# A change to a kernel

A Trainium2 kernel in Tile for eight cores. Each change is traced through the code before it is run; then its result is given, and at the end why.

## The inputs

From the reference program:

~~~python
D_MODEL = 1024
BATCH = 1
SEQ = 1024
DEPTH = 2
DEC_BATCH = 1
DEC_SEQ = 1024
PAST_LEN = 128
HEAD_DIM = 64
A_HEADS = 8
B_HEADS = 8
B_KV_HEADS = 2
A_WIDTH = A_HEADS * HEAD_DIM
B_WIDTH = B_HEADS * HEAD_DIM
B_KV_WIDTH = B_KV_HEADS * HEAD_DIM
MIX_WIDTH = A_WIDTH + B_WIDTH
ATTN_IN = 3 * A_WIDTH + B_WIDTH + 2 * B_KV_WIDTH + MIX_WIDTH
DILATED_PATTERNS = ((128, 1), (512, 4), (2048, 16))
ROPE_THETA = 500000.0
ROPE_DIM = HEAD_DIM // 4
AXIAL_THETA = 10000.0
GRID_W = 64
Q_BLOCK = 128
POOL_WINDOWS = (2, 4, 8, 16)
POOL_GROUPS = 4
POOL_WIDTH = D_MODEL
POOL_GROUP_DIM = POOL_WIDTH // POOL_GROUPS
NORM_EPS = 1e-6
NEG_INF = -1e30
kernel_name = 'hybrid_dilated_axial_pool_encoder'
_drawn_inputs = setup_float32
def setup_float32(seed: int = 0) -> dict:
    key = jax.random.key(0)
    ks = jax.random.split(key, 20)
    n_attn = (DEPTH + 1) // 2
    n_pool = DEPTH // 2
    f32 = jnp.float32
    nrm = lambda k, shp: jax.random.normal(k, shp, f32)
    return {
        'x_prompt': nrm(ks[0], (BATCH, SEQ, D_MODEL)),
        'x_sample': nrm(ks[1], (DEC_BATCH, DEC_SEQ, D_MODEL)),
        'c_prompt': nrm(ks[2], (BATCH, D_MODEL)),
        'c_sample': nrm(ks[3], (DEC_BATCH, D_MODEL)),
        'ada_w': nrm(ks[4], (DEPTH, D_MODEL, 3 * D_MODEL)) * (0.3 * D_MODEL ** -0.5),
        'ada_b': nrm(ks[5], (DEPTH, 3 * D_MODEL)) * 0.01,
        'pre_norm': 1.0 + 0.05 * nrm(ks[6], (DEPTH, D_MODEL)),
        'post_norm': 1.0 + 0.05 * nrm(ks[7], (DEPTH, D_MODEL)),
        'attn_w_in': nrm(ks[8], (n_attn, D_MODEL, ATTN_IN)) * D_MODEL ** -0.5,
        'attn_q_norm': 1.0 + 0.05 * nrm(ks[9], (n_attn, HEAD_DIM)),
        'attn_k_norm': 1.0 + 0.05 * nrm(ks[10], (n_attn, HEAD_DIM)),
        'attn_w_out': nrm(ks[11], (n_attn, MIX_WIDTH, D_MODEL)) * MIX_WIDTH ** -0.5,
        'pool_w_in': nrm(ks[12], (n_pool, D_MODEL, 2 * POOL_WIDTH)) * D_MODEL ** -0.5,
        'pool_w_grp': nrm(ks[13], (n_pool, POOL_GROUPS, POOL_GROUP_DIM, POOL_GROUP_DIM)) * POOL_GROUP_DIM ** -0.5,
        'pool_scale': 1.0 + 0.1 * nrm(ks[14], (n_pool, POOL_WIDTH)),
        'pool_w_out': nrm(ks[15], (n_pool, POOL_WIDTH, D_MODEL)) * POOL_WIDTH ** -0.5,
    }
def setup_float32(seed=0):
    import zlib
    import numpy as np
    out = dict(_drawn_inputs(seed))
    spreads = {}
    factors = {'ada_b': 3.244,
     'pre_norm': 3.012,
     'post_norm': 4.116,
     'attn_q_norm': 8.0,
     'attn_k_norm': 8.0,
     'pool_scale': 3.119}
    for name, (base, spread) in spreads.items():
        noise = np.random.default_rng([zlib.crc32(name.encode()), seed]).standard_normal(out[name].shape)
        drawn = base * np.exp(spread * noise) if base else spread * noise
        out[name] = __import__('jax').numpy.asarray(drawn.astype(out[name].dtype))
    for name, factor in factors.items():
        out[name] = (out[name] * factor).astype(out[name].dtype)
    return out
def setup_inputs():
    return {k: jnp.asarray(v).astype(jnp.bfloat16) for k, v in setup_float32(0).items()}
~~~

## The kernel

This version passes the check below. Parts that the changes do not touch are left out, as marked.

~~~python
import numpy as np
import concourse.bass as bass
from concourse import mybir
F32 = mybir.dt.float32
BF = mybir.dt.bfloat16
H16 = mybir.dt.float16
ACT = mybir.ActivationFunctionType
ALU = mybir.AluOpType
AX = mybir.AxisListType
ET = mybir.EngineType
GROUPS = [list(range(8))]
MESH = ("core_a", "core_b", "hbm")
# ... lines 13 to 20 left out
def _tables():
    t = np.arange(1024, dtype=np.float64)
    T = {}
# ... lines 24 to 62 left out
    on = np.kron(np.eye(2), np.ones((64, 64))) / 64.0
    ond = np.zeros((128, 128))
    ond[0:64] = 1 / 64.0
    ident = np.eye(128)
# ... lines 67 to 69 left out
    T["mh"] = _h(np.concatenate([ident, pa, pbd, dup_i, dup_p, on, ond, np.ones((128, 128)), onesH], 1))
    T["mb"] = _bf(np.concatenate([ident, ident * (-1.0 / 64)], 1))
    p = np.arange(128)[:, None]
    cc = np.arange(256)[None, :]
    nat = (cc - p >= 0) & (cc - p <= 128)
    NEG = -60000.0
    mult = []
    for b in range(2):
        d = 128 * b + p - cc
        mult.append((np.abs(d) <= 64).astype(int) + (d % 4 == 0))
    mult = np.stack(mult, 1)
    lg = np.where(mult == 0, NEG, np.where(mult == 2, np.log(2.0), 0.0))
    mx = np.where(mult == 0, NEG, 0.0)
    nm = np.where(nat, 0.0, NEG)
    T["mk"] = _h(np.concatenate([nm, lg.reshape(128, 512), mx.reshape(128, 512)], 1))
    pc = np.zeros((8, 128, 530))
    for r in range(8):
        tt = 128 * r + np.arange(128)
        for g, w in enumerate((1, 2, 4, 8)):
            cnt = np.clip(tt + w, 0, 1024) - np.clip(tt - w, 0, 1024)
            pc[r, :, 128 * g:128 * g + 128] = 1.0 / cnt
        m = np.ones(16)
        if r == 0:
            m[0:8] = 0
        if r == 7:
            m[8:16] = 0
        pc[r, :, 512:528] = m
        pc[r, :, 528] = 1.0 - r // 4
        pc[r, :, 529] = r // 4
    T["pc"] = _h(pc)
    return T
# ... lines 101 to 107 stand in the diff
        es.enter_context(nc.allow_non_contiguous_dma("small vectors"))
        es.enter_context(nc.allow_low_precision("fp16/bf16 operands"))
        W = es.enter_context(tc.sbuf_pool(name="w", bufs=1))
        PS = es.enter_context(tc.psum_pool(name="ps", bufs=1))
# ... lines 112 to 129 stand in the diff
        wsrc = ins["attn_w_in"][0].rearrange("(k p) n -> p k n", p=128)
        x0 = [W.tile([128, 1024], BF, name=f"x0_{s}") for s in range(2)]
# ... lines 132 to 137 stand in the diff
            src = (ins["x_prompt"] if s == 0 else ins["x_sample"])[0].rearrange("(i p) n -> p i n", p=128)
            def wl(ct, col, n=128, o=0):
                nc.sync.dma_start(out=win[:, :, ct, o:o + n], in_=wsrc[:, :, col:col + n])
            for q in range(4):
                nc.sync.dma_start(out=xb[:, 2 * q:2 * q + 2, :], in_=src[:, 2 * q:2 * q + 2, :])
# ... lines 143 to 175 stand in the diff
        permA, permB, dupI, dupP = (mh[:, 128 * i:128 * i + 128] for i in range(1, 5))
        onesB, onesD, ones = (mh[:, 128 * i:128 * i + 128] for i in range(5, 8))
        onesH = [mh[:, 1024 + 0:1024 + 64]]
        identb = mb[:, 0:128]
        nident = mb[:, 128:256]
        small = W.tile([128, 64], F32, name="small")
        mhalf = small[:, 0:8]
        nc.vector.memset(small[:, 0:8], -0.5)
        epst = small[:, 8:9]
        nc.vector.memset(epst, 1e-6)
        scs = W.tile([128, 8, 2], BF, name="scs")
        tnh = W.tile([128, 8, 2], F32, name="tnh")
        nc.scalar.activation(tnh[:], cT[:], ACT.Tanh, scale=0.5)
        sc2 = W.tile([128, 8, 2], F32, name="sc2")
# ... lines 190 to 211 stand in the diff
        xT = E.tile([128, 8, 1024], H16, name="xT", tag="big2")
        S1 = es.enter_context(tc.sbuf_pool(name="scr", bufs=2))
        def rstd_of(dst, ss, n, rows=128):
            nc.gpsimd.tensor_scalar(out=dst, in0=ss, scalar1=1.0 / 1024, scalar2=1e-6, op0=ALU.mult, op1=ALU.add)
            nc.gpsimd.tensor_tensor(out=dst, in0=dst, in1=mhalf[0:rows, 0:n], op=ALU.pow)
        for i in range(8):
            scr = S1.tile([128, 1024], BF, name="scr")
# ... lines 219 to 225 stand in the diff
                nc.vector.tensor_copy(xT[:, :, 128 * i:128 * i + 128], pt[:])
            else:
                nc.scalar.copy(xT[:, :, 128 * i:128 * i + 128], pt[:])
        pwsrc = ins["pool_w_in"][0].rearrange("(k p) n -> p k n", p=128)
        pwout = E.tile([128, 8, 1024], BF, name="pwout", tag="big0")
        nc.sync.dma_start(out=pwout[:], in_=ins["pool_w_out"][0].rearrange("(k p) n -> p k n", p=128))
        pwinu = E.tile([128, 8, 1024], BF, name="pwinu", tag="big1")
# ... lines 233 to 239 stand in the diff
            nc.vector.tensor_scalar(out=tp[:], in0=m0v[:, lo:lo + 8, 0], scalar1=bias, scalar2=sel[:, 0:1], op0=ALU.add, op1=ALU.mult)
            tq = W.tile([128, 8], F32, name=f"pickq{lo}")
            nc.vector.tensor_scalar(out=tq[:], in0=m0v[:, lo:lo + 8, 1], scalar1=bias, scalar2=sel[:, 1:2], op0=ALU.add, op1=ALU.mult)
            nc.vector.tensor_tensor(out=dst, in0=tp[:], in1=tq[:], op=ALU.add)
        selF = W.tile([128, 2], F32, name="selF")
        nc.vector.tensor_copy(selF[:], sel)
        sel = selF[:]
        zcol = W.tile([128, 2], F32, name="zcol")
        nc.vector.memset(zcol[:, 0:1], 0.0)
        nc.vector.memset(zcol[:, 1:2], 1.0)
        pick(sh0[:], 0, zcol[:, 0:1])
        pick(a0[:], 8, zcol[:, 1:2])
        nc.vector.tensor_tensor(out=a0[:], in0=a0[:], in1=vecs[:, 0, :], op=ALU.mult)
        hT = E.tile([128, 8, 1024], H16, name="hT", tag="big3")
        for k in range(8):
            nc.vector.tensor_scalar(out=hT[:, k, :], in0=xT[:, k, :], scalar1=a0[:, k:k + 1], scalar2=sh0[:, k:k + 1],
# ... lines 256 to 262 stand in the diff
                for k in range(8):
                    nc.tensor.matmul(o[:, 512 * hf:512 * hf + 512], lhsT=win[:, k, ct, :], rhs=hT[:, k, 512 * hf:512 * hf + 512],
                                     start=(k == 0), stop=(k == 7))
            return o
        gs = W.tile([128, 2], F32, name="gs")
        nc.vector.tensor_scalar(out=gs[:, 0:1], in0=gn[:, 0:1], scalar1=0.125, scalar2=None, op0=ALU.mult)
        nc.vector.tensor_copy(gs[:, 1:2], gn[:, 1:2])
# ... lines 270 to 447 stand in the diff
            nc.vector.tensor_copy(y[g][:, 1:8, 0:8], y[g][:, 0:7, 128:136])
            nc.vector.tensor_copy(y[g][:, 0:7, 136:144], y[g][:, 1:8, 8:16])
# ... lines 450 to 456 stand in the diff
                    st = pst(f"stB{h}{k}{hf}")
                    nc.tensor.matmul(st[:], lhsT=kBa[:, 128 * k:128 * k + 128], rhs=qBa[h][:, 512 * hf:512 * hf + 512], start=True, stop=True)
# ... lines 459 to 492 stand in the diff
                        lo, hi, c0 = nat_range(i)
                        n = hi - lo
                        nc.tensor.matmul(st[:, q, c0:c0 + n], lhsT=ident, rhs=maskN[:, c0:c0 + n], start=True, stop=False, skip_group_check=True)
                        nc.tensor.matmul(st[:, q, c0:c0 + n], lhsT=kAa[h][:, 128 * i:128 * i + 128], rhs=qAa[h][:, lo:hi], start=False, stop=True, skip_group_check=True)
# ... lines 497 to 503 stand in the diff
                pf, sf = p[:].rearrange("p a b -> p (a b)"), st[:].rearrange("p a b -> p (a b)")
                nc.scalar.activation(pf[:, lo_:hi_], sf[:, lo_:hi_], ACT.Exp)
                for q in range(2):
                    if u < 4:
                        i = 2 * u + q
                        lo, hi, c0 = nat_range(i)
                        for bank in range(2):
                            a, b = max(lo, 512 * bank), min(hi, 512 * bank + 512)
                            if a < b:
                                pv(o[:, a:b], vnA[h][:, i, :], p[:, q, c0 + a - lo:c0 + b - lo], bank)
                    else:
# ... lines 515 to 549 stand in the diff
            c = cnt[0]
            cnt[0] += 2
            scr = S1.tile([128, 1024], BF, name="scr")
            nc.scalar.activation(scr[0:rows, :], m[0:rows, :], ACT.Square, accum_out=stat[0:rows, c:c + 1])
            rstd_of(stat[0:rows, c + 1:c + 2], stat[0:rows, c:c + 1], 1, rows)
            t = S2.tile([128, 1024], F32, name="rest")
            nc.vector.scalar_tensor_tensor(out=t[0:rows, :], in0=m[0:rows, :], scalar=stat[0:rows, c + 1:c + 2], in1=gb, op0=ALU.mult, op1=ALU.mult)
            nc.vector.tensor_tensor(out=xout, in0=t[0:rows, :], in1=xin, op=ALU.add)
        def norm1(x1, rows, nm):
            c = cnt[0]
            cnt[0] += 2
            scr = S1.tile([128, 1024], BF, name="scr")
            nc.scalar.activation(scr[0:rows, :], x1, ACT.Square, accum_out=stat[0:rows, c:c + 1])
            rstd_of(stat[0:rows, c + 1:c + 2], stat[0:rows, c:c + 1], 1, rows)
            xo = R.tile([128, 1024], H16, name="xn1" + nm)
            nc.vector.tensor_scalar(out=xo[0:rows, :], in0=x1, scalar1=stat[0:rows, c + 1:c + 2], scalar2=None, op0=ALU.mult)
            return xo
        hT1 = [R.tile([128, 8, NT], H16, name=f"hT1_{s}") for s in range(2)]
        mH = po("mH")
        yh = R.tile([128, 8, 64], BF, name="yh")
# ... lines 570 to 574 left out
        for hf in range(2):
            for kt in range(8):
                nc.tensor.matmul(mH[0:64, 512 * hf:512 * hf + 512], lhsT=yh[:, kt, :], rhs=wout[:, kt, 512 * hf:512 * hf + 512],
                                 start=(kt == 0), stop=(kt == 7))
        x1h = R.tile([64, 1024], F32, name="x1h")
        residual(mH, 64, GbH[:], x0h[:], x1h[:], "h")
        xnh = norm1(x1h[:], 64, "h")
        ph = pst("ph", (128, 8, 64), H16)
        for k in range(8):
            nc.tensor.transpose(ph[:, k, :], xnh[0:64, 128 * k:128 * k + 128], ident[0:64, 0:64])
        for s in range(2):
            for e, c0 in ((0, 0), (8, 136)):
                th_ = S2.tile([128, 8, 8], F32, name="thh")
                nc.vector.tensor_tensor(out=th_[:], in0=ph[:, :, 48 * s + e:48 * s + e + 8], in1=a1[:, s, :].unsqueeze(2).to_broadcast([128, 8, 8]), op=ALU.mult)
                nc.vector.tensor_tensor(out=hT1[s][:, :, c0:c0 + 8], in0=th_[:], in1=s1[:, s, :].unsqueeze(2).to_broadcast([128, 8, 8]), op=ALU.add)
        x1 = [R.tile([128, 1024], F32, name=f"x1_{s}") for s in range(2)]
        for s in range(2):
# ... lines 592 to 599 left out
            pt = pst(f"pt1{s}", (128, 8, 128), H16)
# ... lines 601 to 609 left out
        fin = [E.tile([128, 8, 1024], BF, name=f"fin{s}", tag=("big3", "big1")[s]) for s in range(1)]
        for s in range(2):
# ... lines 612 to 622 left out
            og = po(f"og{s}")
# ... lines 624 to 627 left out
            th = S2.tile([128, 1024], BF, name="th")
# ... lines 629 to 658 left out
            if s:
                fin.append(E.tile([128, 8, 1024], BF, name="fin1", tag="big1"))
            fo = R.tile([128, 1024], BF, name=f"fo{s}")
            residual(m, 128, Gb[:, 1, s, :], x1[s][:], fo[:], f"f{s}")
            with tc.collective(replica_groups=GROUPS, shared_outs=[fin[s][:]], sems=1) as cc:
                inc = cc.remote_dma_broadcast_einops(fin[s][:], fo[:], remote_sem=cc.sems[0], repeat="R p n -> S p R n")
                cc.wait_inc(cc.sems[0], inc, acquire=[fin[s][:]])
            nc.sync.dma_start(out=outs[s][0].rearrange("(r p) n -> p r n", p=128), in_=fin[s][:])
~~~

## The check

Each version is built for the chip and then run in the instruction-level simulator with its race detector on. The run must end, and the outputs must be finite and agree with the reference within bounds. A version can fail by a data race, a semaphore race, a deadlock, NaN or inf, wrong values, a read of memory that it has not written, or a refusal by the build. The simulator fills memory that was never written with NaN and refuses most reads of bytes that still belong to an earlier tile. Tile gives a tile its slot at its first write; tiles of one tag take their slots in the order in which the code first writes them, while other ready work may be reordered; a deadlock over slots is found when the kernel is built.

## Change 1, to the kernel above

~~~diff
--- before.py
+++ after.py
@@ -101,7 +101,6 @@
 def kernel(tc, ins, outs):
     nc = tc.nc
     T = {k: nc.inline_tensor(v, name="tb_" + k) for k, v in _tables().items()}
-    pid = nc.partition_id(engines=[ET.SP])
     import contextlib
     es = contextlib.ExitStack()
     with es:
@@ -112,18 +111,17 @@
         def po(name):
             return PS.tile([128, 1024], F32, name=name, tag="o", bufs=2)
         def pst(name, shape=(128, 512), dt=F32):
-            return PS.tile(list(shape), dt, name=name, tag="st", bufs=4)
+            return PS.tile(list(shape), dt, name=name, tag="st", bufs=2)
+        def pmx(name, shape=(128, 512), dt=F32):
+            return PS.tile(list(shape), dt, name=name, tag="mx", bufs=2)
         cT = W.tile([128, 8, 2], BF, name="cT")
         nc.sync.dma_start(out=cT[:, :, 0], in_=ins["c_prompt"][0].rearrange("(p k) -> p k", k=8))
         nc.sync.dma_start(out=cT[:, :, 1], in_=ins["c_sample"][0].rearrange("(p k) -> p k", k=8))
         E = es.enter_context(tc.sbuf_pool(name="early", bufs=1))
-        adaw = [E.tile([128, 8, 384], BF, name="adaw0", tag="adaw"), None]
-        nc.sync.dma_start(out=adaw[0][:], in_=ins["ada_w"][0].rearrange("(p k) n -> p k n", k=8))
-        adab = W.tile([128, 2, 3], BF, name="adab")
+        adaw = E.tile([128, 2, 8, 384], BF, name="adaw", tag="big3")
         for l in range(2):
-            nc.sync.dma_start(out=adab[:, l, :], in_=ins["ada_b"][l].rearrange("(c p) -> p c", p=128))
+            nc.sync.dma_start(out=adaw[:, l], in_=ins["ada_w"][l].rearrange("(p k) n -> p k n", k=8))
         mh = W.tile([128, 8 * 128 + 64], H16, name="mh")
-        nc.sync.dma_start(out=mh[:], in_=T["mh"][:])
         mb = W.tile([128, 256], BF, name="mb")
         xb = E.tile([128, 8, 1024], BF, name="xb", tag="big0")
         win = W.tile([128, 8, 7, 128], BF, name="win")
@@ -132,6 +130,17 @@
         x0h = W.tile([64, 1024], BF, name="x0h")
         nc.vector.memset(x0h[:], 0.0)
         QB, KV, QA, KA, VA, GA, GB = range(7)
+        rope = W.tile([128, 4, 1024], H16, name="rope")
+        adab = W.tile([128, 2, 3], BF, name="adab")
+        vecs = W.tile([128, 5, 8], BF, name="vecs")
+        gn = W.tile([128, 2], BF, name="gn")
+        pc = W.tile([128, 530], H16, name="pc")
+        nc.scalar.dma_start(out=mh[:], in_=T["mh"][:])
+        for l in range(2):
+            nc.scalar.dma_start(out=adab[:, l, :], in_=ins["ada_b"][l].rearrange("(c p) -> p c", p=128))
+        for i, (k, l) in enumerate((("pre_norm", 0), ("pre_norm", 1), ("post_norm", 0), ("post_norm", 1), ("pool_scale", 0))):
+            if i == 0:
+                nc.scalar.dma_start(out=vecs[:, i, :], in_=ins[k][l].rearrange("(k p) -> p k", p=128))
         for arm in tc.SwitchCoreId([ET.SP], n=128):
             r = arm.logical % 8
             s, j = r // 4, r % 4
@@ -143,33 +152,31 @@
             wl(QB, 1536 + 128 * j)
             wl(KV, 2048 + 64 * (j // 2), 64, 0)
             wl(KV, 2176 + 64 * (j // 2), 64, 64)
+            for i, k in enumerate(("cB", "sB")):
+                nc.sync.dma_start(out=rope[:, i, :], in_=T[k][:])
+            nc.sync.dma_start(out=mb[:], in_=T["mb"][:])
+            nc.sync.dma_start(out=pc[:], in_=T["pc"][r])
+            for o in (0, 64):
+                nc.sync.dma_start(out=gn[o:o + 64, 0:1], in_=ins["attn_q_norm"][0].rearrange("(p o) -> p o", o=1))
+            nc.sync.dma_start(out=gn[0:64, 1:2], in_=ins["attn_k_norm"][0].rearrange("(p o) -> p o", o=1))
             wl(QA, 128 * j)
             wl(KA, 512 + 128 * j)
+            for i, k in enumerate(("cA", "sA")):
+                nc.sync.dma_start(out=rope[:, 2 + i, :], in_=T[k][:])
+            wl(GB, 2304 + 512 + 128 * j)
             wl(VA, 1024 + 128 * j)
             wl(GA, 2304 + 128 * j)
-            wl(GB, 2304 + 512 + 128 * j)
             for q, xx in enumerate((ins["x_prompt"], ins["x_sample"])):
                 a = max(128 * r - 8, 0)
                 b = min(128 * r + 128, 1016)
                 nc.sync.dma_start(out=x0h[48 * q:48 * q + 8, :], in_=xx[0, a:a + 8, :])
                 nc.sync.dma_start(out=x0h[48 * q + 8:48 * q + 16, :], in_=xx[0, b:b + 8, :])
-        rope = W.tile([128, 4, 1024], H16, name="rope")
-        for i, k in enumerate(("cB", "sB", "cA", "sA")):
-            nc.sync.dma_start(out=rope[:, i, :], in_=T[k][:])
-        nc.sync.dma_start(out=mb[:], in_=T["mb"][:])
+                nc.sync.dma_start(out=x0[q][:], in_=xx[0, 128 * r:128 * r + 128, :])
         mk = W.tile([128, 1280], H16, name="mk")
         nc.sync.dma_start(out=mk[:], in_=T["mk"][:])
-        pc = W.tile([128, 530], H16, name="pc")
-        nc.sync.dma_start(out=pc[:], in_=T["pc"][bass.ds(pid, 1), :, :].rearrange("a p n -> (a p) n"))
-        vecs = W.tile([128, 5, 8], BF, name="vecs")
         for i, (k, l) in enumerate((("pre_norm", 0), ("pre_norm", 1), ("post_norm", 0), ("post_norm", 1), ("pool_scale", 0))):
-            nc.sync.dma_start(out=vecs[:, i, :], in_=ins[k][l].rearrange("(k p) -> p k", p=128))
-        gn = W.tile([128, 2], BF, name="gn")
-        for o in (0, 64):
-            nc.sync.dma_start(out=gn[o:o + 64, 0:1], in_=ins["attn_q_norm"][0].rearrange("(p o) -> p o", o=1))
-            nc.sync.dma_start(out=gn[o:o + 64, 1:2], in_=ins["attn_k_norm"][0].rearrange("(p o) -> p o", o=1))
-        for s, k in enumerate(("x_prompt", "x_sample")):
-            nc.sync.dma_start(out=x0[s][:], in_=ins[k][0][bass.ds(pid * 128, 128), :])
+            if i > 0:
+                nc.sync.dma_start(out=vecs[:, i, :], in_=ins[k][l].rearrange("(k p) -> p k", p=128))
         wgrp = W.tile([128, 4, 2, 256], BF, name="wgrp")
         nc.sync.dma_start(out=wgrp[:], in_=ins["pool_w_grp"][0].rearrange("g (k p) n -> p g k n", p=128))
         ident = mh[:, 0:128]
@@ -190,22 +197,23 @@
         nc.vector.scalar_tensor_tensor(out=sc2[:], in0=tnh[:], scalar=1.0, in1=cT[:], op0=ALU.add, op1=ALU.mult)
         scf = W.tile([128, 8, 2], H16, name="scf")
         nc.vector.tensor_scalar(out=scf[:], in0=sc2[:], scalar1=0.5, scalar2=None, op0=ALU.mult)
-        modl = [W.tile([128, 3, 2], F32, name=f"modl{l}") for l in range(2)]
-        moda = [W.tile([128, 8, 3, 2], F32, name=f"moda{l}") for l in range(2)]
-        def ada(l):
-            pm = pst(f"pm{l}", (128, 3, 2))
+        nc.scalar.preload_act_table_set("natural_log_exp_and_others")
+        modl = W.tile([128, 2, 6], F32, name="modl")
+        moda = W.tile([128, 8, 2, 6], F32, name="moda")
+        pm = pst("pm", (128, 2, 3, 2))
+        for l in range(2):
             for ct in range(3):
                 for k in range(8):
-                    nc.tensor.matmul(pm[:, ct, :], lhsT=adaw[l][:, k, 128 * ct:128 * ct + 128], rhs=scf[:, k, :],
+                    nc.tensor.matmul(pm[:, l, ct, :], lhsT=adaw[:, l, k, 128 * ct:128 * ct + 128], rhs=scf[:, k, :],
                                      start=(k == 0), stop=(k == 7))
-            nc.vector.tensor_tensor(out=modl[l][:], in0=pm[:], in1=adab[:, l, :].unsqueeze(2).to_broadcast([128, 3, 2]), op=ALU.add)
-            with tc.collective(replica_groups=GROUPS, shared_outs=[moda[l][:]], sems=1) as cc:
-                inc = cc.remote_dma_broadcast_einops(moda[l][:], modl[l][:], remote_sem=cc.sems[0],
-                                                     repeat="R p c s -> S p R c s")
-                cc.wait_inc(cc.sems[0], inc, acquire=[moda[l][:]])
-        ada(0)
-        adaw[1] = E.tile([128, 8, 384], BF, name="adaw1", tag="adaw")
-        nc.sync.dma_start(out=adaw[1][:], in_=ins["ada_w"][1].rearrange("(p k) n -> p k n", k=8))
+        nc.vector.tensor_tensor(out=modl[:].rearrange("p l (c s) -> p (l c) s", s=2), in0=pm[:].rearrange("p l c s -> p (l c) s"),
+                                in1=adab[:].rearrange("p l c -> p (l c)").unsqueeze(2).to_broadcast([128, 6, 2]), op=ALU.add)
+        with tc.collective(replica_groups=GROUPS, shared_outs=[moda[:]], sems=1) as cc:
+            inc = cc.remote_dma_broadcast_einops(moda[:], modl[:], remote_sem=cc.sems[0], repeat="R p l c -> S p R l c")
+            cc.wait_inc(cc.sems[0], inc, acquire=[moda[:]])
+        modv = W.tile([128, 2, 24, 2], F32, name="modv")
+        def unpack(l, eng):
+            eng.tensor_copy(modv[:, l].rearrange("p (r c) s -> p r (c s)", c=3), moda[:, :, l, :])
         ssx = W.tile([128, 8], F32, name="ssx")
         rsx = W.tile([128, 8], F32, name="rsx")
         xn = E.tile([128, 8, 1024], H16, name="xn", tag="big1")
@@ -219,7 +227,7 @@
             nc.scalar.activation(scr[:], xb[:, i, :], ACT.Square, accum_out=ssx[:, i:i + 1])
             rstd_of(rsx[:, i:i + 1], ssx[:, i:i + 1], 1)
             nc.vector.tensor_scalar(out=xn[:, i, :], in0=xb[:, i, :], scalar1=rsx[:, i:i + 1], scalar2=None, op0=ALU.mult)
-            pt = pst(f"pt{i}", (128, 8, 128), H16)
+            pt = (pst, pmx)[i % 2](f"pt{i}", (128, 8, 128), H16)
             for k in range(8):
                 nc.tensor.transpose(pt[:, k, :], xn[:, i, 128 * k:128 * k + 128], ident)
             if i % 2:
@@ -233,7 +241,8 @@
         nc.sync.dma_start(out=pwinu[:], in_=pwsrc[:, :, 0:1024])
         a0 = W.tile([128, 8], F32, name="a0")
         sh0 = W.tile([128, 8], F32, name="sh0")
-        m0v = moda[0][:].rearrange("p r c s -> p (r c) s")
+        unpack(0, nc.vector)
+        m0v = modv[:, 0]
         sel = pc[:, 528:530]
         def pick(dst, lo, bias):
             tp = W.tile([128, 8], F32, name=f"pick{lo}")
@@ -256,7 +265,6 @@
                                     op0=ALU.mult, op1=ALU.add)
         pwing = E.tile([128, 8, 1024], BF, name="pwing", tag="big2")
         nc.sync.dma_start(out=pwing[:], in_=pwsrc[:, :, 1024:2048])
-        ada(1)
         def proj(ct):
             o = po(f"pj{ct}")
             for hf in range(2):
@@ -270,178 +278,116 @@
         es2 = contextlib.ExitStack()
         A = es2.enter_context(tc.sbuf_pool(name="attn", bufs=1))
         S2 = es2.enter_context(tc.sbuf_pool(name="scr2", bufs=2))
-        def rope_finish(base, perm_lhsT, base_lhsT, nk, ci, out, rstd, nm):
-            for hf in range(2):
-                sl = slice(512 * hf, 512 * hf + 512)
-                pp = pst(f"pp{nm}{hf}")
-                nc.tensor.matmul(pp[:], lhsT=perm_lhsT, rhs=base[0:nk, sl], start=True, stop=True)
-                t1 = S2.tile([128, 512], H16, name="rt1")
-                nc.vector.tensor_tensor(out=t1[:], in0=pp[:], in1=rope[:, ci + 1, sl], op=ALU.mult)
-                t2 = S2.tile([128, 512], H16, name="rt2")
-                if base_lhsT is None:
-                    nc.vector.tensor_tensor(out=t2[:], in0=base[:, sl], in1=rope[:, ci, sl], op=ALU.mult)
-                else:
-                    pi = pst(f"pi{nm}{hf}")
-                    nc.tensor.matmul(pi[:], lhsT=base_lhsT, rhs=base[0:nk, sl], start=True, stop=True)
-                    nc.vector.tensor_tensor(out=t2[:], in0=pi[:], in1=rope[:, ci, sl], op=ALU.mult)
-                if rstd is None:
-                    nc.vector.tensor_tensor(out=out[:, sl], in0=t1[:], in1=t2[:], op=ALU.add)
-                else:
-                    t3 = S2.tile([128, 512], H16, name="rt3")
-                    nc.vector.tensor_tensor(out=t3[:], in0=t1[:], in1=t2[:], op=ALU.add)
-                    nc.vector.tensor_tensor(out=out[:, sl], in0=t3[:], in1=rstd[:, sl], op=ALU.mult)
-        def rstd_cols(o, np_, lhsT, nm):
-            sq = S1.tile([128, 1024], BF, name="sq" + nm, tag="scr")
-            r = A.tile([128, 1024], H16, name="rs" + nm)
-            nc.scalar.activation(sq[0:np_, :], o[0:np_, :], ACT.Square)
-            for hf in range(2):
-                sl = slice(512 * hf, 512 * hf + 512)
-                pq = pst(f"pq{nm}{hf}")
-                nc.tensor.matmul(pq[:], lhsT=lhsT, rhs=sq[0:np_, sl], start=True, stop=True)
-                ln = S2.tile([128, 512], F32, name="ln", tag="f5", bufs=4)
-                nc.scalar.activation(ln[:], pq[:], ACT.Ln, bias=epst)
-                nc.scalar.activation(r[:, sl], ln[:], ACT.Exp, scale=-0.5)
-            return r
-        oqb = proj(QB)
-        qg = A.tile([128, 1024], H16, name="qg", tag="base", bufs=2)
-        nc.scalar.activation(qg[:], oqb[:], ACT.Copy, scale=gs[:, 0:1])
-        rq = rstd_cols(oqb, 128, onesB, "q")
-        okv = proj(KV)
-        kg = A.tile([128, 1024], H16, name="kg", tag="base", bufs=2)
-        nc.scalar.activation(kg[0:64, :], okv[0:64, :], ACT.Copy, scale=gs[0:64, 1:2])
-        vTB = A.tile([128, 1024], BF, name="vTB")
-        nc.scalar.copy(vTB[64:128, :], okv[64:128, :])
-        rk = rstd_cols(okv, 64, onesD[0:64, :], "k")
-        qB = A.tile([128, 1024], H16, name="qB")
-        rope_finish(qg, permB, None, 128, 0, qB, rq[:], "qb")
-        kB = A.tile([128, 1024], H16, name="kB")
-        rope_finish(kg, dupP[0:64, :], dupI[0:64, :], 64, 0, kB, rk[:], "kb")
-        def augs(src, h, dt, nm, kval=None):
-            a = A.tile([65, 1024], dt, name=nm)
-            nc.vector.tensor_copy(a[0:64, :], src[64 * h:64 * h + 64, :])
-            if kval is not None:
-                nc.gpsimd.memset(a[64:65, :], kval)
-            return a
-        kBa = augs(kB, 0, H16, "kBa", 64.0)
-        qBa = [augs(qB, h, H16, f"qBa{h}") for h in range(2)]
+        SP_ = es2.enter_context(tc.sbuf_pool(name="p", bufs=4))
+        def aug(nm, val):
+            t = A.tile([65, 1024], H16, name=nm)
+            nc.gpsimd.memset(t[64:65, :], val)
+            return t
+        kBa = aug("kBa", 64.0)
+        qBa = [aug(f"qBa{h}", 0.0) for h in range(2)]
+        kAa = [aug(f"kAa{h}", 64.0) for h in range(2)]
+        qAa = [aug(f"qAa{h}", 0.0) for h in range(2)]
         mzB = A.tile([128, 2, 8, 65], BF, name="mzB")
         nc.gpsimd.memset(mzB[:], 0.0)
         mzA = A.tile([128, 2, 16, 65], BF, name="mzA")
         nc.gpsimd.memset(mzA[:], 0.0)
         mxp = A.tile([128, 2, 8, 2], F32, name="mxp")
-        def smaxB(i):
-            for kh in range(2):
-                ss = [pst(f"sb{i}{kh}{h}") for h in range(2)]
-                for h in range(2):
+        def rope_finish(base, perm, nk, ci, outs_, rstd, nm, eng):
+            for hf in range(2):
+                sl = slice(512 * hf, 512 * hf + 512)
+                pp = pst(f"pp{nm}{hf}")
+                nc.tensor.matmul(pp[0:nk, :], lhsT=perm[0:nk, 0:nk], rhs=base[0:nk, sl], start=True, stop=True)
+                t2 = S2.tile([128, 512], H16, name="rt2")
+                eng.tensor_tensor(out=t2[0:nk, :], in0=base[0:nk, sl], in1=rope[0:nk, ci, sl], op=ALU.mult)
+                t1 = S2.tile([128, 512], H16, name="rt1")
+                nc.vector.tensor_tensor(out=t1[0:nk, :], in0=pp[0:nk, :], in1=rope[0:nk, ci + 1, sl], op=ALU.mult)
+                if rstd is None:
+                    x, y_, op = t1, t2, ALU.add
+                else:
+                    t3 = S2.tile([128, 512], H16, name="rt3")
+                    nc.vector.tensor_tensor(out=t3[0:nk, :], in0=t1[0:nk, :], in1=t2[0:nk, :], op=ALU.add)
+                    x, y_, op = t3, None, ALU.mult
+                for h, o in enumerate(outs_):
                     hs = slice(64 * h, 64 * h + 64)
-                    nc.tensor.matmul(ss[h][:], lhsT=qB[hs, 128 * i:128 * i + 128], rhs=kB[hs, 512 * kh:512 * kh + 512],
-                                     start=True, stop=True)
-                for h in range(2):
-                    nc.vector.tensor_reduce(out=mxp[:, h, i, kh:kh + 1], in_=ss[h][:], axis=AX.X, op=ALU.max)
+                    i1 = y_[hs, :] if rstd is None else rstd[hs, sl]
+                    nc.vector.tensor_tensor(out=o[0:64, sl], in0=x[hs, :], in1=i1, op=op)
+        def rstd_cols(o, np_, lhsT, nm):
+            sq = S1.tile([128, 1024], BF, name="sq" + nm, tag="scr")
+            r = A.tile([128, 1024], H16, name="rs" + nm)
+            nc.scalar.activation(sq[0:np_, :], o[0:np_, :], ACT.Square)
+            for hf in range(2):
+                sl = slice(512 * hf, 512 * hf + 512)
+                pq = pmx(f"pq{nm}{hf}")
+                nc.tensor.matmul(pq[0:np_, :], lhsT=lhsT, rhs=sq[0:np_, sl], start=True, stop=True)
+                ln = S2.tile([128, 512], F32, name="ln", tag="f5", bufs=4)
+                nc.scalar.activation(ln[0:np_, :], pq[0:np_, :], ACT.Ln, bias=epst[0:np_, :])
+                nc.scalar.activation(r[0:np_, sl], ln[0:np_, :], ACT.Exp, scale=-0.5)
+            return r
+        oqb = proj(QB)
+        rq = rstd_cols(oqb, 128, onesB, "q")
+        qg = A.tile([128, 1024], H16, name="qg", tag="base", bufs=2)
+        nc.vector.tensor_scalar(out=qg[:], in0=oqb[:], scalar1=gs[:, 0:1], scalar2=None, op0=ALU.mult)
+        okv = proj(KV)
+        rk = rstd_cols(okv, 64, onesB[0:64, 0:64], "k")
+        kg = A.tile([128, 1024], H16, name="kg", tag="base", bufs=2)
+        nc.vector.tensor_scalar(out=kg[0:64, :], in0=okv[0:64, :], scalar1=gs[0:64, 1:2], scalar2=None, op0=ALU.mult)
+        vTB = A.tile([128, 1024], BF, name="vTB")
+        nc.scalar.copy(vTB[64:128, :], okv[64:128, :])
+        rope_finish(qg, permB, 128, 0, qBa, rq, "qb", nc.vector)
+        rope_finish(kg, permB, 64, 0, [kBa], rk, "kb", nc.vector)
+        def smaxB(h):
+            for i in range(8):
+                for kh in range(2):
+                    ss = pmx(f"sb{h}{i}{kh}")
+                    nc.tensor.matmul(ss[:], lhsT=qBa[h][:, 128 * i:128 * i + 128], rhs=kBa[:, 512 * kh:512 * kh + 512], start=True, stop=True)
+                    nc.vector.tensor_reduce(out=mxp[:, h, i, kh:kh + 1], in_=ss[:], axis=AX.X, op=ALU.max)
+            nc.vector.tensor_tensor(out=mzB[:, h, :, 64], in0=mxp[:, h, :, 0], in1=mxp[:, h, :, 1], op=ALU.max)
+            for hf in range(2):
+                pr = pmx(f"prB{h}{hf}")
+                for c in range(4):
+                    nc.tensor.matmul(pr[0:65, 128 * c:128 * c + 128], lhsT=mzB[:, h, 4 * hf + c, :], rhs=nident, start=True, stop=True)
+                nc.scalar.copy(qBa[h][64:65, 512 * hf:512 * hf + 512], pr[64:65, :])
+        smaxB(0)
         oqa = proj(QA)
         qa0 = A.tile([128, 1024], H16, name="qa0", tag="base", bufs=2)
         nc.scalar.mul(qa0[:], oqa[:], 0.125)
-        qA = A.tile([128, 1024], H16, name="qA")
-        rope_finish(qa0, permA, None, 128, 2, qA, None, "qa")
         oka = proj(KA)
         ka0 = A.tile([128, 1024], H16, name="ka0", tag="base", bufs=2)
         nc.scalar.copy(ka0[:], oka[:])
-        kA = A.tile([128, 1024], H16, name="kA")
-        rope_finish(ka0, permA, None, 128, 2, kA, None, "ka")
-        kAa = [augs(kA, h, H16, f"kAa{h}", 64.0) for h in range(2)]
-        qAa = [augs(qA, h, H16, f"qAa{h}") for h in range(2)]
-        for i in range(4):
-            smaxB(i)
-        ova = proj(VA)
-        vTA = A.tile([128, 1024], BF, name="vTA")
-        nc.scalar.copy(vTA[:], ova[:])
-        for i in range(4, 8):
-            smaxB(i)
-        sg = []
-        for ct, nm in ((GA, "a"), (GB, "b")):
-            og = proj(ct)
-            th = S2.tile([128, 1024], BF, name="th")
-            nc.scalar.activation(th[:], og[:], ACT.Tanh, scale=0.5)
-            g = A.tile([128, 1024], BF, name="sg" + nm)
-            nc.vector.scalar_tensor_tensor(out=g[:], in0=th[:], scalar=1.0, in1=og[:], op0=ALU.add, op1=ALU.mult)
-            sg.append(g)
-        wout = E.tile([128, 8, 1024], BF, name="wout", tag="big3")
-        nc.sync.dma_start(out=wout[:], in_=ins["attn_w_out"][0].rearrange("(k p) n -> p k n", p=128))
         vnA = [A.tile([128, 8, 128], BF, name=f"vnA{h}") for h in range(2)]
         vcA = [A.tile([128, 8, 128], BF, name=f"vcA{h}") for h in range(2)]
         vB = [A.tile([128, 8, 128], BF, name=f"vB{h}") for h in range(2)]
         for h in range(2):
             o1 = 64 * (1 - h)
-            for t in (vnA[h], vcA[h], vB[h]):
+            for t in (vB[h], vnA[h], vcA[h]):
                 nc.gpsimd.memset(t[:, :, o1:o1 + 64], 1.0)
-        pvb = pst("pvb", (128, 8, 64), BF)
+        pvb = pmx("pvb", (128, 8, 64), BF)
         for i in range(8):
             nc.tensor.transpose(pvb[:, i, :], vTB[64:128, 128 * i:128 * i + 128], identb[64:128, 64:128])
         for h in range(2):
-            nc.vector.tensor_copy(vB[h][:, :, 64 * h:64 * h + 64], pvb[:])
-        pvn = pst("pvn", (128, 8, 128), BF)
-        for i in range(8):
-            nc.tensor.transpose(pvn[:, i, :], vTA[:, 128 * i:128 * i + 128], identb)
-        for h in range(2):
-            nc.vector.tensor_copy(vnA[h][:, :, 64 * h:64 * h + 64], pvn[:, :, 64 * h:64 * h + 64])
-        pvc = pst("pvc", (128, 8, 128), BF)
-        vTAc = vTA[:].rearrange("p (t r) -> p r t", r=4)
-        for r in range(4):
-            for b in range(2):
-                nc.tensor.transpose(pvc[:, 2 * r + b, :], vTAc[:, r, 128 * b:128 * b + 128], identb)
-        for h in range(2):
-            nc.vector.tensor_copy(vcA[h][:, :, 64 * h:64 * h + 64], pvc[:, :, 64 * h:64 * h + 64])
-        nc.vector.tensor_tensor(out=mzB[:, :, :, 64], in0=mxp[:, :, :, 0], in1=mxp[:, :, :, 1], op=ALU.max)
-        for h in range(2):
-            for hf in range(2):
-                pr = pst(f"prB{h}{hf}")
-                for c in range(4):
-                    nc.tensor.matmul(pr[0:65, 128 * c:128 * c + 128], lhsT=mzB[:, h, 4 * hf + c, :], rhs=nident, start=True, stop=True)
-                nc.scalar.copy(qBa[h][64:65, 512 * hf:512 * hf + 512], pr[64:65, :])
-        qAc = qA[:].rearrange("p (t r) -> p r t", r=4)
-        kAc = kA[:].rearrange("p (t r) -> p r t", r=4)
-        maskN = mk[:, 0:256]
-        maskL = mk[:, 256:768].rearrange("p (b c) -> p b c", b=2)
-        maskX = mk[:, 768:1280].rearrange("p (b c) -> p b c", b=2)
-        def nat_range(i):
-            lo = max(128 * i - 64, 0)
-            hi = min(128 * i + 192, 1024)
-            return lo, hi, lo - (128 * i - 64)
-        def smaxA(u):
-            ss = [pst(f"sa{u}{h}", (128, 2, 256)) for h in range(2)]
-            info = []
-            for q in range(2):
-                idx = 2 * u + q
-                for h in range(2):
-                    hs = slice(64 * h, 64 * h + 64)
-                    if idx < 8:
-                        lo, hi, o = nat_range(idx)
-                        n = hi - lo
-                        l, rr, msk = qA[hs, 128 * idx:128 * idx + 128], kA[hs, lo:hi], maskN[:, o:o + n]
-                    else:
-                        r, b = (idx - 8) // 2, (idx - 8) % 2
-                        n = 256
-                        l, rr, msk = qAc[hs, r, 128 * b:128 * b + 128], kAc[hs, r, :], maskX[:, b, :]
-                    nc.tensor.matmul(ss[h][:, q, 0:n], lhsT=l, rhs=rr, start=True, stop=True)
-                    info.append((h, q, n, msk, idx))
-            for h, q, n, msk, idx in info:
-                sc = S2.tile([128, 256], BF, name="sascr")
-                nc.vector.tensor_tensor_reduce(out=sc[:, 0:n], in0=ss[h][:, q, 0:n], in1=msk, op0=ALU.add, op1=ALU.max,
-                                               scale=1.0, scalar=-1e30, accum_out=mzA[:, h, idx, 64:65])
-        SP_ = es2.enter_context(tc.sbuf_pool(name="p", bufs=4))
+            nc.scalar.copy(vB[h][:, :, 64 * h:64 * h + 64], pvb[:])
         y = [A.tile([128, 8, NT], BF, name=f"y{g}") for g in range(2)]
         ya = [W.tile([128, 8, NT], BF, name=f"ya{g}") for g in range(2)]
         for g in range(2):
             nc.gpsimd.memset(y[g][:, 0, 0:8], 0.0)
             nc.gpsimd.memset(y[g][:, 7, 136:144], 0.0)
+        sg = [None, None]
+        def gate(g, ct, nm):
+            og = proj(ct)
+            th = S1.tile([128, 1024], BF, name="th", tag="scr")
+            nc.scalar.activation(th[:], og[:], ACT.Tanh, scale=0.5)
+            sg[g] = A.tile([128, 1024], BF, name="sg" + nm)
+            nc.vector.scalar_tensor_tensor(out=sg[g][:], in0=th[:], scalar=1.0, in1=og[:], op0=ALU.add, op1=ALU.mult)
         def normalise(o, h, g):
             vs, ds = slice(64 * h, 64 * h + 64), slice(64 * (1 - h), 64 * (1 - h) + 64)
             for hf in range(2):
                 sl = slice(512 * hf, 512 * hf + 512)
-                rd = S2.tile([128, 512], F32, name="rd", tag="f5", bufs=4)
-                nc.vector.reciprocal(rd[vs, :], o[ds, sl])
+                ln = S2.tile([128, 512], F32, name="lnd", tag="f5", bufs=4)
+                nc.scalar.activation(ln[vs, :], o[ds, sl], ACT.Ln)
+                rd = S2.tile([128, 512], BF, name="rd", tag="rd", bufs=4)
+                nc.scalar.activation(rd[vs, :], ln[vs, :], ACT.Exp, scale=-1.0)
                 rg = S2.tile([128, 512], F32, name="rg", tag="f5", bufs=4)
-                nc.gpsimd.tensor_tensor(out=rg[vs, :], in0=rd[vs, :], in1=sg[g][vs, sl], op=ALU.mult)
+                nc.vector.tensor_tensor(out=rg[vs, :], in0=rd[vs, :], in1=sg[g][vs, sl], op=ALU.mult)
                 nc.vector.scalar_tensor_tensor(out=y[g][vs, 4 * hf:4 * hf + 4, 8:136], in0=o[vs, sl].rearrange("p (s t) -> p s t", s=4), scalar=0.5,
                                                in1=rg[vs, :].rearrange("p (s t) -> p s t", s=4), op0=ALU.mult, op1=ALU.mult)
         def exchange(g):
@@ -450,7 +396,7 @@
             with tc.collective(replica_groups=GROUPS, shared_outs=[ya[g][:]], sems=1) as cc:
                 inc = cc.remote_dma_broadcast_einops(ya[g][:], y[g][:], remote_sem=cc.sems[0], rearrange="R p S t -> S p R t")
                 cc.wait_inc(cc.sems[0], inc, acquire=[ya[g][:]])
-        for h in range(2):
+        def attnB(h):
             o = po(f"oB{h}")
             for k in range(8):
                 for hf in range(2):
@@ -459,34 +405,53 @@
                     p = SP_.tile([128, 512], BF, name="pB")
                     nc.scalar.activation(p[:], st[:], ACT.Exp)
                     nc.tensor.matmul(o[:, 512 * hf:512 * hf + 512], lhsT=vB[h][:, k, :], rhs=p[:], start=(k == 0), stop=(k == 7))
-                if h == 0:
-                    smaxA(k)
-            normalise(o, h, 1)
-        exchange(1)
-        for h in range(2):
-            for hf in range(2):
-                pn = pst(f"prN{h}{hf}")
+            return o
+        maskN = mk[:, 0:256]
+        maskL = mk[:, 256:768].rearrange("p (b c) -> p b c", b=2)
+        maskX = mk[:, 768:1280].rearrange("p (b c) -> p b c", b=2)
+        qc = [qAa[h][:].rearrange("p (t r) -> p r t", r=4) for h in range(2)]
+        kc = [kAa[h][:].rearrange("p (t r) -> p r t", r=4) for h in range(2)]
+        def nat_range(i):
+            lo = max(128 * i - 64, 0)
+            hi = min(128 * i + 192, 1024)
+            return lo, hi, lo - (128 * i - 64)
+        def smaxA(h):
+            for u in range(8):
+                ss = pmx(f"sa{u}{h}", (128, 2, 256))
+                for q in range(2):
+                    idx = 2 * u + q
+                    if idx < 8:
+                        lo, hi, o = nat_range(idx)
+                        n = hi - lo
+                        l, rr, msk = qAa[h][:, 128 * idx:128 * idx + 128], kAa[h][:, lo:hi], maskN[:, o:o + n]
+                    else:
+                        r, b = (idx - 8) // 2, (idx - 8) % 2
+                        n = 256
+                        l, rr, msk = qc[h][:, r, 128 * b:128 * b + 128], kc[h][:, r, :], maskX[:, b, :]
+                    nc.tensor.matmul(ss[:, q, 0:n], lhsT=l, rhs=rr, start=True, stop=True)
+                    sc = S2.tile([128, 256], BF, name="sascr")
+                    nc.vector.tensor_tensor_reduce(out=sc[:, 0:n], in0=ss[:, q, 0:n], in1=msk, op0=ALU.add, op1=ALU.max,
+                                                   scale=1.0, scalar=-1e30, accum_out=mzA[:, h, idx, 64:65])
+            for hf in range(2):
+                sl = slice(512 * hf, 512 * hf + 512)
+                pn = pmx(f"prN{h}{hf}")
                 for c in range(4):
                     nc.tensor.matmul(pn[0:65, 128 * c:128 * c + 128], lhsT=mzA[:, h, 4 * hf + c, :], rhs=nident, start=True, stop=True)
-                pq = pst(f"prC{h}{hf}", (128, 128, 4))
+                tn = S2.tile([65, 512], F32, name="tn", tag="f5", bufs=4)
+                nc.scalar.copy(tn[64:65, :], pn[64:65, :])
+                pq = pmx(f"prC{h}{hf}", (128, 128, 4))
                 for r in range(4):
                     nc.tensor.matmul(pq[0:65, :, r], lhsT=mzA[:, h, 8 + 2 * r + hf, :], rhs=nident, start=True, stop=True)
-                tn = S2.tile([65, 512], F32, name="tn", tag="f5", bufs=4)
-                nc.vector.tensor_copy(tn[64:65, :], pn[64:65, :])
-                nc.vector.tensor_tensor(out=qAa[h][64:65, 512 * hf:512 * hf + 512], in0=tn[64:65, :],
-                                        in1=pq[64:65].rearrange("p a b -> p (a b)"), op=ALU.min)
-        for h in range(2):
+                nc.vector.tensor_tensor(out=qAa[h][64:65, sl], in0=tn[64:65, :], in1=pq[64:65].rearrange("p a b -> p (a b)"), op=ALU.min)
+        def attnA(h):
             o = po(f"oA{h}")
             oc = o[:].rearrange("p (t r) -> p r t", r=4)
-            qc = qAa[h][:].rearrange("p (t r) -> p r t", r=4)
-            kc = kAa[h][:].rearrange("p (t r) -> p r t", r=4)
             first = [True, True]
             def pv(ob, lhsT, rhs, bank):
                 nc.tensor.matmul(ob, lhsT=lhsT, rhs=rhs, start=first[bank], stop=True, skip_group_check=True)
                 first[bank] = False
             for u in range(8):
                 st = pst(f"stA{h}{u}", (128, 2, 256))
-                blocks = []
                 for q in range(2):
                     if u < 4:
                         i = 2 * u + q
@@ -497,7 +462,7 @@
                     else:
                         r, b = u - 4, q
                         nc.tensor.matmul(st[:, q, :], lhsT=ident, rhs=maskL[:, b, :], start=True, stop=False, skip_group_check=True)
-                        nc.tensor.matmul(st[:, q, :], lhsT=kc[:, r, 128 * b:128 * b + 128], rhs=qc[:, r, :], start=False, stop=True, skip_group_check=True)
+                        nc.tensor.matmul(st[:, q, :], lhsT=kc[h][:, r, 128 * b:128 * b + 128], rhs=qc[h][:, r, :], start=False, stop=True, skip_group_check=True)
                 p = SP_.tile([128, 2, 256], BF, name="pB")
                 lo_ = 64 if u == 0 else 0
                 hi_ = 448 if u == 3 else 512
@@ -515,35 +480,72 @@
                         r = u - 4
                         for bank in range(2):
                             pv(oc[:, r, 128 * bank:128 * bank + 128], vcA[h][:, 2 * r + q, :], p[:, q, 128 * bank:128 * bank + 128], bank)
-            normalise(o, h, 0)
+            return o
+        gate(1, GB, "b")
+        gate(0, GA, "a")
+        nc.scalar.preload_act_table_set("natural_log_exp_and_others")
+        o = attnB(0)
+        normalise(o, 0, 1)
+        smaxB(1)
+        rope_finish(qa0, permA, 128, 2, qAa, None, "qa", nc.gpsimd)
+        rope_finish(ka0, permA, 128, 2, kAa, None, "ka", nc.gpsimd)
+        o = attnB(1)
+        normalise(o, 1, 1)
+        smaxA(0)
+        ova = proj(VA)
+        vTA = A.tile([128, 1024], BF, name="vTA")
+        nc.scalar.copy(vTA[:], ova[:])
+        pvn = pst("pvn", (128, 8, 128), BF)
+        for i in range(8):
+            nc.tensor.transpose(pvn[:, i, :], vTA[:, 128 * i:128 * i + 128], identb)
+        for h in range(2):
+            nc.vector.tensor_copy(vnA[h][:, :, 64 * h:64 * h + 64], pvn[:, :, 64 * h:64 * h + 64])
+        pvc = pst("pvc", (128, 8, 128), BF)
+        vTAc = vTA[:].rearrange("p (t r) -> p r t", r=4)
+        for r in range(4):
+            for b in range(2):
+                nc.tensor.transpose(pvc[:, 2 * r + b, :], vTAc[:, r, 128 * b:128 * b + 128], identb)
+        for h in range(2):
+            nc.vector.tensor_copy(vcA[h][:, :, 64 * h:64 * h + 64], pvc[:, :, 64 * h:64 * h + 64])
+        wout = E.tile([128, 8, 1024], BF, name="wout", tag="big3")
+        nc.sync.dma_start(out=wout[:], in_=ins["attn_w_out"][0].rearrange("(k p) n -> p k n", p=128))
+        exchange(1)
+        G = W.tile([128, 2, 2, 8], F32, name="G")
+        a1 = W.tile([128, 2, 8], F32, name="a1")
+        s1 = W.tile([128, 2, 8], F32, name="s1")
+        unpack(1, nc.gpsimd)
+        for s in range(2):
+            for l in range(2):
+                nc.gpsimd.tensor_tensor(out=G[:, l, s, :], in0=modv[:, l, 16:24, s], in1=vecs[:, 2 + l, :], op=ALU.mult)
+            nc.gpsimd.tensor_copy(s1[:, s, :], modv[:, 1, 0:8, s])
+            nc.gpsimd.tensor_scalar(out=a1[:, s, :], in0=modv[:, 1, 8:16, s], scalar1=1.0, scalar2=None, op0=ALU.add)
+            nc.gpsimd.tensor_tensor(out=a1[:, s, :], in0=a1[:, s, :], in1=vecs[:, 1, :], op=ALU.mult)
+        psc = W.tile([128, 8], F32, name="psc")
+        nc.gpsimd.tensor_scalar(out=psc[:], in0=vecs[:, 4, :], scalar1=0.5, scalar2=None, op0=ALU.mult)
+        Gb = W.tile([128, 2, 2, 1024], H16, name="Gb")
+        GbH = W.tile([64, 1024], H16, name="GbH")
+        def make_gb(l, s):
+            for hf in range(2):
+                pg = pst(f"pg{l}{s}{hf}")
+                for k in range(4):
+                    dg = S2.tile([128, 128], H16, name="dg")
+                    nc.gpsimd.tensor_scalar(out=dg[:], in0=ident, scalar1=G[:, l, s, 4 * hf + k:4 * hf + k + 1], scalar2=None, op0=ALU.mult)
+                    nc.tensor.matmul(pg[:, 128 * k:128 * k + 128], lhsT=ones, rhs=dg[:], start=True, stop=True)
+                nc.scalar.copy(Gb[:, l, s, 512 * hf:512 * hf + 512], pg[:])
+                if l == 0:
+                    nc.scalar.copy(GbH[32 * s:32 * s + 32, 512 * hf:512 * hf + 512], pg[32 * s:32 * s + 32, :])
+        for l in range(2):
+            for s in range(2):
+                make_gb(l, s)
+        o = attnA(0)
+        normalise(o, 0, 0)
+        smaxA(1)
+        o = attnA(1)
+        normalise(o, 1, 0)
         exchange(0)
         es2.close()
         S2 = es.enter_context(tc.sbuf_pool(name="scr3", bufs=2))
         R = es.enter_context(tc.sbuf_pool(name="rows", bufs=1))
-        G = W.tile([128, 2, 2, 8], F32, name="G")
-        a1 = W.tile([128, 2, 8], F32, name="a1")
-        s1 = W.tile([128, 2, 8], F32, name="s1")
-        for s in range(2):
-            for l in range(2):
-                mv = moda[l][:].rearrange("p r c s -> p (r c) s")
-                nc.gpsimd.tensor_tensor(out=G[:, l, s, :], in0=mv[:, 16:24, s], in1=vecs[:, 2 + l, :], op=ALU.mult)
-            nc.gpsimd.tensor_copy(s1[:, s, :], mv[:, 0:8, s])
-            nc.gpsimd.tensor_scalar(out=a1[:, s, :], in0=mv[:, 8:16, s], scalar1=1.0, scalar2=None, op0=ALU.add)
-            nc.gpsimd.tensor_tensor(out=a1[:, s, :], in0=a1[:, s, :], in1=vecs[:, 1, :], op=ALU.mult)
-        psc = W.tile([128, 8], F32, name="psc")
-        nc.gpsimd.tensor_scalar(out=psc[:], in0=vecs[:, 4, :], scalar1=0.5, scalar2=None, op0=ALU.mult)
-        Gb = R.tile([128, 2, 2, 1024], H16, name="Gb")
-        GbH = R.tile([64, 1024], H16, name="GbH")
-        for l in range(2):
-            for s in range(2):
-                pg = po(f"pg{l}{s}")
-                for k in range(8):
-                    dg = S2.tile([128, 128], H16, name="dg")
-                    nc.gpsimd.tensor_scalar(out=dg[:], in0=ident, scalar1=G[:, l, s, k:k + 1], scalar2=None, op0=ALU.mult)
-                    nc.tensor.matmul(pg[:, 128 * k:128 * k + 128], lhsT=ones, rhs=dg[:], start=True, stop=True)
-                nc.scalar.copy(Gb[:, l, s, :], pg[:])
-        nc.vector.tensor_copy(GbH[0:32, :], Gb[0:32, 0, 0, :])
-        nc.vector.tensor_copy(GbH[32:64, :], Gb[32:64, 0, 1, :])
         stat = W.tile([128, 24], F32, name="stat")
         cnt = [0]
         def residual(m, rows, gb, xin, xout, nm):
~~~

### Trace

1. The diff, hunk by hunk.
   - Head: `pid` is removed.
   - PSUM: `st` drops from 4 to 2 bufs and a tag `mx` with 2 bufs is added.
   - `adaw` becomes one `[128, 2, 8, 384]` tile under tag `big3`. `mh`, `adab` and `vecs[:, 0]` load on the scalar queue.
   - `rope`, `adab`, `vecs`, `gn` and `pc` are declared before the core switch.
   - Core switch: `rope`, `mb`, `pc`, `gn` and `x0` are loaded inside the arms. The write of `gn` column 1 changes shape.
   - Ada: `pm`, `modl` and `moda` become one tile each, with one collective. `modv` and `unpack` are new, and an activation table preload is added.
   - `pt` alternates `st` and `mx`; `m0v` reads `modv`; `ada(1)` goes.
   - Attention: `rope_finish` writes `qBa`, `kBa`, `qAa` and `kAa` directly. `qB`, `kB`, `qA` and `kA` go. `smaxB`, `smaxA`, `attnB` and `attnA` become functions per head, and `gate` a function per group.
   - `normalise` uses Ln and Exp on the scalar engine, with a BF `rd`.
   - Tail: the order is new, and `G`, `Gb` and `GbH` are built before `attnA`, with `Gb` and `GbH` in `W`.

2. PSUM count. `o` is 2 tiles of 4096 bytes, so 4 banks. `st` is 2 banks and `mx` is 2 banks. The total is 8, the number per partition. `pt` is 8*128*2 = 2048 bytes, one bank; `ss` in `smaxA` is 2*256*4 = 2048 bytes. Each fits one buffer.

3. SBUF growth. `Gb` adds 8192 and `GbH` 2048 bytes while `A` is open. Against this `qB`, `kB`, `qA` and `kA` leave 8192, the old `adaw` tag leaves 6144 and `th` in `S2` leaves 4096. `rd` adds 4*1024, `dg` 512 and `modv` 384. The sum is about 3 KiB less, so space does not decide.

4. Tag `big3`. `adaw` takes 2*8*384*2 = 12288 bytes, under the 16384 of `hT`. Does `hT` wait on something that waits on `hT`? `adaw` is last read by the `pm` matmuls; `hT` needs `a0`, which needs `moda`, which needs `modl`, which needs `pm`. The chain runs one way. `wout` follows `proj(VA)`, the last reader of `hT`, in code order.

5. Ada shapes. For `l`=0, `ct`=0 eight matmuls run with start at `k`=0 and stop at `k`=7, then `ct`=1, and `l`=1, `ct`=2 is last. Every group finishes before the next opens in the bank. The Trainium skill's PSUM page says that a first matmul clears bits and not data, so finished columns stay. `modl` is viewed as `[128, 6, 2]`, matching the bias `[128, 6]` broadcast to 2. `moda[:, :, l, :]` is `[128, 8, 6]`, and so is the rearranged `modv[:, l]`. `pick` reads `m0v[:, 0:8, 0]` after `unpack(0, nc.vector)`.

6. Core switch, first uses. `pc[:]` gets `T["pc"][r]`, 128 by 530, in the arm. `x0[q]` gets rows 128r to 128r+127; for r = 7 that ends at 1023. All four `rope` slots are written: `i`=0,1 and `2 + i`=2,3. `vecs` slot 0 comes from scalar and slots 1 to 4 from sync. `adab` is written in full on the scalar queue.

7. `gn`, by element. The new lines are `for o in (0, 64): nc.sync.dma_start(out=gn[o:o + 64, 0:1], ...)` and, outside that inner loop, `nc.sync.dma_start(out=gn[0:64, 1:2], ...)`. Column 0 is written on partitions 0 to 127. Column 1 is written on 0 to 63 only. The removed code wrote `gn[o:o + 64, 1:2]` for both halves. Who writes partitions 64 to 127 of column 1? The tile is `gn = W.tile([128, 2], BF, name="gn")` with no memset, and no other printed line writes it.

8. Readers of that column. The attention code now uses `gs[0:64, 1:2]` only, for `kg`. That alone would suit the halved load. But `gs` is filled by an unchanged line: `nc.vector.tensor_copy(gs[:, 1:2], gn[:, 1:2])`. Its source is all 128 partitions. Partitions 64 to 127 of `gn[:, 1]` are read with no write before them. It stands after the nested `proj` and runs on every core and schedule. `W` has one buffer per name and `gn` shares no tag, so nothing else fills those bytes under that name. The resulting `gs[64:128, 1]` is used by nobody, so no output takes it, but the read itself is of unwritten memory.

9. Attention B. `kBa` row 64 holds 64.0 and `qBa` row 64 holds 0.0 by memset, so `smaxB(0)` over 65 rows adds 0. `nident` is -1/64 of the identity, so `pr[64]` is minus the maximum over 64 and the later product with 64.0 subtracts the maximum. `mzB[:, h, :, 64]` is written per head, the rest is zero from memset. For `h`=1, `smaxB(1)` runs after `attnB(0)` and before `attnB(1)`, as needed.

10. Rope for `kg`. `nk`=64, with `perm[0:64, 0:64]`, `base[0:64]` and `rope[0:64]`; the sole output is `kBa`. `t3` and `rstd` are read on 0 to 63, both written. For `qBa`, `h`=1 reads `x[64:128]` and `rstd[64:128]`, two inputs starting in one quadrant, and writes partitions 0 to 63. `rstd_cols` for k uses `onesB[0:64, 0:64]`, value 1/64, the same mean over 64 as before.

11. Slots in attention. `base` has 2 bufs with order `qg`, `kg`, `qa0`, `ka0`; the ropes of `qg` and `kg` stand before `qa0` is written. `o` runs `oqb`, `okv`, `oqa`, `oka`, the two gates, `oB0`, `oB1`, `ova`, `oA0`, `oA1`; each is read out before the second next is written. `f5` takes `ln`, `lnd`, `rg` and `tn`, none kept past its half. No cycle is found.

12. Attention A. `smaxA(0)` reads `qAa[0]` row 64 as 0.0, then overwrites it by the minimum; `vnA` and `vcA` are filled from `ova` before `attnA(0)`. In `normalise`, Ln reads the 64 rows of summed weights, positive because each row's maximum is subtracted. `rd` and `sg` are both on `vs`.

13. Tail. `make_gb` reads `G` from `unpack(1, nc.gpsimd)`, which follows the collective. `GbH[32*s : 32*s + 32]` is written for both `s` over both halves. GpSimd touches no PSUM in these lines: `dg` reads `ident` and `G`. The bodies of some tail lines are left out.

14. Weighing. Slots, space, shapes and orders close. The unclosed point is step 8: the full-height copy of `gn[:, 1:2]` after only 64 partitions were loaded. It is certain on every schedule, and comes before attention. The unwritten bytes hold NaN, so a report as NaN on the way is the nearest alternative; the cause is a read of memory never written. The forecast is failure there.

Verdict before the run: it reads memory that it has not written, or goes out of bounds (chance of passing: 12 in 100).

### Result

The version read memory that it had not written, or went out of bounds.

~~~text
concourse.bass_interp.WorkerFailure: Worker process crashed during simulation: 2 (exit code 1), 3 (exit code 1), 5 (exit code 1), 6 (exit code 1), 8 (exit code 1)
Worker 2 raised RuntimeError: Attempt to read data for sbuf tensor gn_120 (id: 18) accessed memory that's partially uninitialized
(The other workers' errors are in this exception's `raised`, and on stderr.)
~~~

## Trying a fix

Step 8 found this fault: the tensor in the message, `gn_120`, is the tile `gn`, whose column 1 is loaded on partitions 0 to 63 only, while `nc.vector.tensor_copy(gs[:, 1:2], gn[:, 1:2])` reads all 128. The only printed reader of the result takes `gs[0:64, 1:2]`, so the copy should cover those partitions alone.

~~~diff
--- before.py
+++ after.py
@@ -275,5 +275,5 @@
         gs = W.tile([128, 2], F32, name="gs")
         nc.vector.tensor_scalar(out=gs[:, 0:1], in0=gn[:, 0:1], scalar1=0.125, scalar2=None, op0=ALU.mult)
-        nc.vector.tensor_copy(gs[:, 1:2], gn[:, 1:2])
+        nc.vector.tensor_copy(gs[0:64, 1:2], gn[0:64, 1:2])
         es2 = contextlib.ExitStack()
         A = es2.enter_context(tc.sbuf_pool(name="attn", bufs=1))
~~~

The copy now reads exactly the 64 partitions that the load writes, and `kg` reads only `gs[0:64, 1:2]`, so no unwritten byte of `gn` is read. The patch adds no tile, slot or instruction, so space totals and counts stay. The risk is a second fault that the early stop hid: the simulation never reached the attention functions, the new `normalise` or the tail, and `Ln` there needs positive sums. Steps 9 to 13 found those closed, so passing is more likely than not. Chance of passing: 77 in 100.

The patched version passed the check.

The pass confirms the cause in the simulator, though the patched version was not run on a chip. The patch cures the fault and gives up neither an overlap nor a part of the change. Loading `gn[64:128, 1:2]` again would also mend it, with one more DMA, for values whose copy in `gs` no printed line uses. The forecast's "the simulation never reached the attention functions" is more than the message shows: it does not say how far each engine had got.

## Why change 1 failed

The rule that decides the case comes from the stated check: a `tensor_copy` may not read bytes that nothing has written, here even though no output uses the value. Before the change, column 1 was loaded in the same loop over both halves as column 0, so the full-height copy was covered. The old code too used only the lower half of the result for `kg`.

A chip's result would not suffer by the code: the copy is per partition, and the stale upper half of `gs` is used by no printed line.

The trace in hindsight. Steps 7 and 8 decided it, and both hold.

Step 13 rests partly on left-out tail lines, and its source for `G` is incomplete: the `l` = 0 half of `G` reads the part of `modv` that `unpack(0, nc.vector)` fills, and only the `l` = 1 half depends on `unpack(1, nc.gpsimd)`. The pass of the patched version bears out the conclusions of steps 9 to 12 in the simulator.

To carry over. When a change narrows a load to part of a tile, check every remaining reader of that tile, unchanged lines included, for a slice that still covers bytes that nothing else has written.
